# A change to a kernel

A Trainium2 kernel in Tile. Each change is traced through the code before it is run; then its result is given, and at the end why.

## The inputs

From the reference program:

~~~python
D_MODEL = 1024
BATCH = 1
SEQ = 256
DEPTH = 2
CTX_LEN = 256
GRID_W = 64
N_MIXERS = 2
FFN_DIM = 2816
N_FOURIER_GROUPS = 4
FOURIER_GROUP_DIM = D_MODEL // N_FOURIER_GROUPS
RET_HEADS = 4
RET_QK_DIM = D_MODEL // RET_HEADS
RET_V_DIM = 2 * D_MODEL // RET_HEADS
RET_QK_TOTAL = RET_HEADS * RET_QK_DIM
RET_V_TOTAL = RET_HEADS * RET_V_DIM
RET_IN_DIM = 2 * RET_QK_TOTAL + 2 * RET_V_TOTAL
RET_CHUNK = 128
ROPE_BASE = 10000.0
N_MOD = 9
NORM_EPS = 1e-6
N_FOURIER_LAYERS = (DEPTH + N_MIXERS - 1) // N_MIXERS
N_RET_LAYERS = DEPTH // N_MIXERS
D_FF = 2816
HG_DK = 128
HG_HEADS = D_MODEL // HG_DK
HG_DV = D_MODEL // HG_HEADS
HG_WK = HG_HEADS * HG_DK
HG_WV = HG_HEADS * HG_DV
HG_CHUNK = 64
ATT_PATTERNS = ((128, 1), (512, 4), (2048, 16))
ATT_GROUPS = 3
ATT_HEADS = 4
ATT_DH = 128
ATT_W = ATT_GROUPS * ATT_HEADS * ATT_DH
ATT_OUT = ATT_HEADS * ATT_DH
ROPE_THETA = 10000.0
EPS = 1e-6
P_IN = sum(SPLIT_SIZES)
_drawn_inputs = setup_inputs
def setup_inputs(seed=0):
    out = dict(first_inputs(seed))
    for name, value in second_inputs(seed + 1).items():
        if name != "x":
            out[name + "_2"] = value
    return out
def setup_inputs(seed=0):
    import zlib
    import numpy as np
    out = dict(_drawn_inputs(seed))
    spreads = {}
    factors = {'ada_b': 2.926,
     'norm_g': 4.055,
     'four_b': 8.0,
     'hgrn_lb_logits_2': 3.436,
     'attn_q_norm_2': 8.0,
     'attn_k_norm_2': 8.0}
    for name, (base, spread) in spreads.items():
        noise = np.random.default_rng([zlib.crc32(name.encode()), seed]).standard_normal(out[name].shape)
        drawn = base * np.exp(spread * noise) if base else spread * noise
        out[name] = __import__('jax').numpy.asarray(drawn.astype(out[name].dtype))
    for name, factor in factors.items():
        out[name] = (out[name] * factor).astype(out[name].dtype)
    return out
~~~

## The kernel

This version passes the check below. Parts that the changes do not touch are left out, as marked.

~~~python
import numpy as np
from collections import deque
from contextlib import ExitStack
import concourse.bass as bass
import concourse.tile as tile
from concourse import mybir
from concourse._compat import with_exitstack
F32 = mybir.dt.float32
F32R = mybir.dt.float32r
I32 = mybir.dt.int32
U8 = mybir.dt.uint8
AF = mybir.ActivationFunctionType
OP = mybir.AluOpType
# ... lines 14 to 16 left out
KT = 8
N1 = 512
N2 = 256
FF = 2816
FT = FF // 128
EPS = 1e-6
NRAW = 4
NSLOT = 44
NMM = 6
VEC = [("c", 8), ("c_ctx", 8), ("ada_b", 144), ("norm_g", 48), ("final_g", 8), ("four_b", 8),
# ... lines 27 to 34 left out
def const_tables():
# ... lines 36 to 49 left out
    row = np.repeat(np.arange(4, dtype=f), 64)
    col = np.tile(np.arange(64, dtype=f), 4)
    a = np.concatenate([row[:, None] * inv, col[:, None] * inv], axis=1).astype(f)
# ... lines 53 to 74 left out
class Ker:
    def __init__(self, tc, I, out, plan):
        self.tc, self.nc, self.I, self.out = tc, tc.nc, I, out
        self.V, self.A, self.T = self.nc.vector, self.nc.scalar, self.nc.tensor
        self.free = deque(range(NSLOT))
        self.where = {}
        self.peak = 0
        self.plan = plan
        self.asked = []
        self.ndma = self.nspl = self.nget = 0
        self.wget, self.wsplit, self.hold = -1, 0, None
        self.rawt, self.splt = {}, {}
        self.bg = deque()
# ... lines 88 to 93 stand in the diff
        self.raw = ctx.enter_context(tc.tile_pool(name="raw", bufs=NRAW))
        self.wsp = ctx.enter_context(tc.tile_pool(name="wsp", bufs=3))
        self.tmpp = ctx.enter_context(tc.tile_pool(name="tmpp", bufs=4))
        self.ar = ctx.enter_context(tc.tile_pool(name="ar", bufs=1))
        self.stp = ctx.enter_context(tc.tile_pool(name="stp", bufs=2))
        self.psp = ctx.enter_context(tc.tile_pool(name="psp", bufs=NMM, space=PSUM))
        self.pax = ctx.enter_context(tc.tile_pool(name="pax", bufs=8 - NMM, space=PSUM))
    def alloc(self, shape, dt=F32):
        i = self.free.popleft()
# ... lines 103 to 107 left out
    def rel(self, *ts):
        for t in ts:
            i, _ = self.where.pop(id(t))
            self.free.append(i)
    def tmp(self, shape, dt=F32):
        return self.tmpp.tile(shape, dt, name="tmp", tag="tmp")
# ... lines 114 to 117 left out
    def _dma(self, i):
        src, raw = self.plan[i]
        t = self.raw.tile([128, 2048], F32, name="raw", tag="raw")
        n = src.shape[1] * src.shape[2]
        v = t[:, :n].rearrange("p (k c) -> p k c", k=src.shape[1])
        self.nc.sync.dma_start(v, src)
        self.rawt[i] = (t, v, n)
    def _split(self, i):
        src, raw = self.plan[i]
        if raw:
# ... lines 128 to 131 left out
        self.A.activation(wh[:, :n], t[:, :n], AF.Copy)
        self.V.tensor_sub(wl[:, :n], t[:, :n], wh[:, :n].bitcast(F32))
        k = src.shape[1]
# ... lines 135 to 147 left out
    def get(self, src, raw=False):
        self.asked.append((src, raw))
        i = self.nget
        self.nget += 1
        if self.plan is None:
            return (self.nc, self.nc) if not raw else self.nc
        assert self.plan[i] == (src, raw) or str(self.plan[i]) == str((src, raw))
        if not raw:
            self.wget += 1
        self.pump()
        if raw:
            return self.rawt.pop(i)[1]
        return self.splt.pop(i)
    def getw(self, w, k0, k1, c0, c1):
        return self.get(w.rearrange("(k p) m -> p k m", p=128)[:, k0:k1, c0:c1])
    def tick(self):
        if self.urgent:
            f = self.urgent.popleft()
# ... lines 166 to 177 stand in the diff
        while self.pend:
            self.pend.popleft()()
    def mm3(self, ps, ah, al, bh, bl, first, last):
        T = self.T
        T.matmul(ps, ah, bh, start=first, stop=False)
        T.matmul(ps, ah, bl, start=False, stop=False)
        T.matmul(ps, al, bh, start=False, stop=last)
    def split_to(self, h, l, src):
        self.A.activation(h, src, AF.Copy)
# ... lines 187 to 197 stand in the diff
            V.scalar_tensor_tensor(y, a, 1.5, y, OP.add, OP.mult)
        return y
class Split:
    def __init__(self, K, nt, n):
        self.K, self.n, self.per = K, n, 512 // n
        self.hs, self.ls = [], []
        self.grow(nt)
    def grow(self, nt):
        K, n = self.K, self.n
        cnt = -(-nt // self.per)
        self.hs += [K.alloc([128, self.per, n], F32R) for _ in range(cnt)]
        self.ls += [K.alloc([128, self.per, n], F32R) for _ in range(cnt)]
    def h(self, k, a=0, b=None):
        return self.hs[k // self.per][:, k % self.per, a:b or self.n]
    def l(self, k, a=0, b=None):
        return self.ls[k // self.per][:, k % self.per, a:b or self.n]
    def rel(self):
        self.K.rel(*[t for t in self.hs + self.ls if t is not None])
# ... lines 216 to 218 left out
class Many:
    def __init__(self, K, nt, n, dt=F32):
        self.K, self.n, self.per = K, n, 512 // n
        cnt = -(-nt // self.per)
        self.ts = [K.alloc([128, self.per, n], dt) for _ in range(cnt)]
    def __call__(self, k, a=0, b=None):
        return self.ts[k // self.per][:, k % self.per, a:b or self.n]
    def rel(self):
        self.K.rel(*self.ts)
# ... lines 228 to 235 left out
LAT, CTX = slice(0, 256), slice(256, 512)
STREAM = (LAT, CTX)
class Model(Ker):
    def consts(self):
        nc, V = self.nc, self.V
        self.vec = self.cst.tile([128, NVEC], F32, name="vec")
        nc.scalar.dma_start(self.vec, self.I["vecs"])
        self.ident = self.cst.tile([128, 128], F32, name="ident")
        nc.scalar.dma_start(self.ident, self.I["ident"])
        self.x = self.cst.tile([128, KT, N1], F32, name="x")
        self.ada_begin()
        xv = self.I["xT"].rearrange("(k p) t -> p k t", p=128)
        nc.scalar.dma_start(self.x[:, :, LAT], xv[:, :, LAT])
# ... lines 249 to 253 left out
        self.rb = self.cst.tile([128, N2], F32, name="rb")
        self.sqs = self.cst.tile([128, N1], F32, name="sqs")
        self.mod = self.cst.tile([128, 72, 2], F32, name="mod")
        self.ca = self.cst.tile([128, 24, 2], F32, name="ca")
# ... lines 258 to 263 left out
    def v(self, name, off=0, n=8):
        return self.vec[:, VOFF[name] + off:VOFF[name] + off + n]
    def ada_first(self, ch):
        V, A, T = self.V, self.A, self.T
        w = self.I["ada_n"].rearrange("(k p) m -> p k m", p=128)
        pa = self.aux([128, 256])
        for k in range(0, KT, 2):
            r = self.get(w[:, k:k + 2, ch * D:(ch + 1) * D], raw=True)
# ... lines 272 to 276 left out
        sb = self.tmp([128, 256])
        A.activation(sb, pa, AF.Copy)
# ... lines 279 to 281 left out
        bias = self.v("ada_b", 8 * ch).rearrange("p (j i) -> p i j", i=2)
        m = self.mod[:, 8 * ch:8 * ch + 8, :].rearrange("p (j i) s -> p i j s", i=2)
        for s in range(2):
            src = pt.rearrange("p i (j q) -> p i j q", j=4)[:, :, :, s]
            V.tensor_tensor(m[:, :, :, s], src, bias, OP.add)
        self.ada_use(0, ch)
    def ada_use(self, l, ch):
        V = self.V
        g = ch // 3
        if ch % 3 == 1:
            ng = self.v("norm_g", 24 * l + 8 * g)
            for s in range(2):
                V.scalar_tensor_tensor(self.ca[:, 8 * g:8 * g + 8, s], self.mod[:, 8 * ch:8 * ch + 8, s],
                                       1.0, ng, OP.add, OP.mult)
        if ch in (2, 8):
            V.tensor_scalar(self.cm[:, (ch // 8) * 8:(ch // 8) * 8 + 8, :],
                            self.mod[:, 8 * ch:8 * ch + 8, :], 0.5, None, OP.mult)
    def ada_begin(self):
        self.cb = []
        for n in ("c", "c_ctx"):
            t = [self.alloc([128, 512]) for _ in range(2)]
            src = self.I[n + "_row"]
            for i in range(2):
                self.nc.scalar.dma_start(t[i], bass.AP(tensor=src.tensor, offset=src.offset + 512 * i,
                                                       ap=[[0, 128], [1, 512]])
                                         if self.plan is not None else None)
            self.cb.append(t)
        self.bg.append(lambda: [self.A.activation(t, t, AF.Silu) for tt in self.cb for t in tt])
    def ada_steps(self, l, ch):
# ... lines 311 to 340 stand in the diff
            q = sqs
        else:
            q = self.tmp([128, c.stop - c.start])
        if scale is None:
            self.A.activation(q, src, AF.Square)
# ... lines 346 to 353 stand in the diff
                          start=True, stop=True)
        return pc
    def rstd(self, c):
        return self.rsqrt(self.mean_sq(self.sqs[:, c]), 2)
    def bcast(self, pb, r, n):
# ... lines 359 to 365 stand in the diff
        def one():
            st["r"] = self.rstd(c)
        def tiles(d0, d1):
            def f():
                if d0 == 0:
# ... lines 371 to 388 stand in the diff
            e = slice(128 * m, 128 * m + 128)
            self.mm3(ps, wh[:, k - k0, e], wl[:, k - k0, e], X.h(k - j0, c.start, c.stop),
                     X.l(k - j0, c.start, c.stop), first and k == k0, last and k == k1 - 1)
    def gemm_n(self, ps, u, X, tt, k0=0, k1=KT):
        wh, wl = u
        for k in range(k0, k1):
# ... lines 395 to 401 stand in the diff
            G = Gs[f0] = Split(self, f1 - f0, N1)
            for f in range(f0, f1, 2):
                ug = self.getw(wg, 0, KT, 128 * f, 128 * f + 256)
                pg = [self.mm() for _ in range(2)]
                if f == 0:
                    self.hold = self.wget
                    uu = self.getw(wu, 0, KT, 128 * f, 128 * f + 256)
                    pu = [self.mm() for _ in range(2)]
                    for c in STREAM:
                        for u, p in ((ug, pg), (uu, pu)):
                            for m in range(2):
                                self.gemm_t(p[m][:, c], u, H, m, c, 0, KT, True, True)
# ... lines 414 to 416 left out
                    for m in range(2):
                        self.ffn_act(G, m, pg[m], pu[m], N1)
                    continue
                for m in range(2):
                    self.gemm_t(pg[m], ug, H, m, both, 0, KT, True, True)
                    self.tick()
                uu = self.getw(wu, 0, KT, 128 * f, 128 * f + 256)
                for m in range(2):
                    pu = self.mm()
                    self.gemm_t(pu, uu, H, m, both, 0, KT, True, True)
                    self.ffn_act(G, f - f0 + m, pg[m], pu, N1)
                    self.tick()
            self.flush()
        def down(f0, f1):
            G = Gs[f0]
            ks = ((f0, f0 + 5), (f0 + 5, f1)) if f1 - f0 > 8 else ((f0, f1),)
            for mp in range(4):
                pd = [self.mm() for _ in range(2)]
                for k0, k1 in ks:
                    u = self.getw(wd, k0, k1, 256 * mp, 256 * mp + 256)
                    for m in range(2):
                        self.gemm_t(pd[m], u, G, m, both, k0, k1, k0 == f0, k1 == f1, f0)
                        if k1 == f1:
                            self.resid(2 * mp + m, pd[m], gate, both)
                        self.tick()
            G.rel()
        up(0, 10)
        down(0, 10)
# ... lines 445 to 452 stand in the diff
        for s in range(2):
            e = slice(max(c.start, STREAM[s].start), min(c.stop, STREAM[s].stop))
# ... lines 455 to 479 stand in the diff
        n = N2 + 2 if shift else N2
        cx, c = slice(0, n), slice(0, N2)
        for hi, (f0, f1) in enumerate(self.HALVES):
            G = Split(self, f1 - f0, N2)
            for f in range(f0, f1, 2):
                ug = self.getw(wg, 0, KT, 128 * f, 128 * f + 256)
                pg = [self.mm([128, n]) for _ in range(2)]
                for m in range(2):
                    self.gemm_t(pg[m], ug, X, m, cx, 0, KT, True, True)
                    self.tick()
                uu = self.getw(wu, 0, KT, 128 * f, 128 * f + 256)
                for m in range(2):
                    pu = self.mm([128, n])
                    self.gemm_t(pu, uu, X, m, cx, 0, KT, True, True)
                    self.ffn_act(G, f - f0 + m, pg[m], pu, N2, self.rb, shift)
# ... lines 495 to 497 left out
            self.flush()
            km = (f0 + f1) // 2
            for mp in range(4):
                pd = [self.mm([128, N2]) for _ in range(2)]
                for k0, k1 in ((f0, km), (km, f1)):
                    u = self.getw(wd, k0, k1, 256 * mp, 256 * mp + 256)
                    for m in range(2):
                        self.gemm_t(pd[m], u, G, m, c, k0, k1, k0 == f0, k1 == f1, f0)
# ... lines 506 to 510 left out
            G.rel()
    def ffn_act(self, G, f, pg, pu, n, rb=None, shift=False):
        V, A = self.V, self.A
        sg = self.tmp([128, n])
        g = self.tmp([128, n])
# ... lines 516 to 518 left out
        elif shift:
            b = self.stp.tile([128, 2], F32, name="sh", tag="sh", bufs=4)
# ... lines 521 to 523 left out
            A.activation(sg, sg, AF.Silu, bias=b[:, 0:1])
            V.tensor_mul(g, pu[:, :n], rb)
            V.scalar_tensor_tensor(g, g, b[:, 1:2], sg, OP.add, OP.mult)
# ... lines 527 to 531 left out
        A.activation(G.h(f), g, AF.Copy)
        self.flush()
        self.defer(lambda: V.tensor_sub(G.l(f), g, G.h(f).bitcast(F32)))
    def resid_half(self, d, ps):
        self.V.scalar_tensor_tensor(self.x[:, d, LAT], ps, 0.5, self.x[:, d, LAT], OP.mult, OP.add)
    def dft_load(self):
        nc = self.nc
        r1 = [self.alloc([128, 512]) for _ in range(2)]
        r2 = self.alloc([128, 2, 256])
        for i in range(2):
            nc.scalar.dma_start(r1[i], self.I["dft1"][:, i])
        nc.scalar.dma_start(r2, self.I["dft2"])
        h = [self.alloc([128, 512], F32R) for _ in range(2)]
        l = [self.alloc([128, 512], F32R) for _ in range(2)]
        h2, l2 = self.alloc([128, 2, 256], F32R), self.alloc([128, 2, 256], F32R)
        for i in range(2):
            self.split_to(h[i], l[i], r1[i])
        self.split_to(h2, l2, r2)
        self.rel(*r1, r2)
        self.dft = (h, l, h2, l2)
    def fourier(self, H, g_next):
        V, A, T = self.V, self.A, self.T
        th, tl, sh, sl = self.dft
        Ys = [Split(self, 0, N2) for _ in range(2)]
        steps = [(g, s) for s in range(2) for g in range(4)]
        UV = {}
        def one(g, s):
            uh = [self.alloc([128, 512], F32R) for _ in range(2)]
            ul = [self.alloc([128, 512], F32R) for _ in range(2)]
            for tt in range(2):
                ps = self.mm()
                for dt in range(2):
                    k, c = 2 * g + dt, 256 * s + 128 * tt
                    self.mm3(ps, H.h(k, c, c + 128), H.l(k, c, c + 128), th[dt], tl[dt], dt == 0, dt == 1)
# ... lines 566 to 568 left out
            if s == 1:
                H.rel_k(2 * g)
                H.rel_k(2 * g + 1)
# ... lines 572 to 578 left out
                    c = slice(128 * mt, 128 * mt + 128)
                    e = slice(256 + 128 * mt, 384 + 128 * mt)
                    self.mm3(ps, uh[nt][:, c], ul[nt][:, c], th[nt][:, :256], tl[nt][:, :256], nt == 0, False)
                    self.mm3(ps, uh[nt][:, e], ul[nt][:, e], sh[:, nt], sl[:, nt], False, nt == 1)
                k = 2 * g + mt
                self.split_to(Y.h(k), Y.l(k), ps)
                self.tick()
            self.rel(*uh, *ul)
# ... lines 587 to 592 stand in the diff
        two(*steps[-1])
        h, l, h2, l2 = self.dft
        self.rel(*h, *l, h2, l2)
        w = self.I["four_w"][0]
        gate = lambda d, s: self.mod[:, 40 + d, s:s + 1]
        for i in range(2):
            u = self.getw(w, 0, 4, 512 * i, 512 * i + 512)
            for m in range(4):
                ps = self.mm()
                for s, c in enumerate(STREAM):
                    self.gemm_t(ps[:, c], u, Ys[s], m, LAT, 0, 4, True, True)
                self.resid(4 * i + m, ps, gate, slice(0, N1))
                self.tick()
        def evac(d, ps, c):
            s = c.start // 256
            t = self.tmp([128, 256])
            V.tensor_scalar(t, ps, self.v("four_b", d, 1), gate(d, s), OP.add, OP.mult)
# ... lines 610 to 613 left out
        H = self.by_stream(Shift, 4, w, None, g_next, evac)
        for Y in Ys:
            Y.rel()
        return H
    def ret_prep(self):
        nc, V = self.nc, self.V
        self.rr = [self.alloc([128, 2, 256]) for _ in range(2)]
        for i in range(2):
            nc.scalar.dma_start(self.rr[i], self.I["rrope"][:, 2 * i:2 * i + 2])
        self.dist = self.alloc([128, 2, 256])
        nc.scalar.dma_start(self.dist, self.I["dist"])
        src = self.I["ret_decay"]
        t = self.cst.tile([128, 4, 8], F32, name="dec")
        nc.scalar.dma_start(t[:, 0], bass.AP(tensor=src.tensor, offset=src.offset, ap=[[0, 128], [1, 8]])
                            if self.plan is not None else None)
        V.tensor_scalar(t[:, 1], t[:, 0], -1.0, None, OP.mult)
        V.tensor_tensor(t[:, 2], t[:, 0], t[:, 1], OP.max)
        V.tensor_scalar(t[:, 1], t[:, 2], -1.0, None, OP.mult)
        V.tensor_scalar(t[:, 3], t[:, 2], -256.0, None, OP.mult)
        self.dec = t
    def ret_mask(self, hd):
        V, A = self.V, self.A
# ... lines 636 to 639 left out
        t = self.tmp([128, 2, 256])
        V.tensor_scalar(ml, self.dist, 0.0, nd[:, f], OP.max, OP.mult)
        V.tensor_scalar(t, self.dist, 0.0, pd[:, b], OP.min, OP.mult)
# ... lines 643 to 647 left out
        A.activation(mc, self.dist, AF.Exp, bias=nd256[:, f], scale=nd[:, f])
        t2 = self.tmp([128, 2, 256])
        A.activation(t2, self.dist, AF.Exp, bias=nd256[:, b], scale=pd[:, b])
        V.tensor_add(mc, mc, t2)
        return ml, mc
    def rope(self, dst, ps, ct, st):
        V = self.V
        a, b = self.tmp([128, 2, 256]), self.tmp([128, 2, 256])
# ... lines 656 to 661 left out
    def retention(self, H, after):
        V, A, T = self.V, self.A, self.T
        wi, wo = self.I["ret_w_in"][0], self.I["ret_w_out"][0]
        gate = lambda d, s: self.mod[:, 40 + d, s:s + 1]
        def out_proj(hd, O, last):
            for mp in range(2):
                u = self.getw(wo, 4 * hd, 4 * hd + 4, 512 * mp, 512 * mp + 512)
                for m in range(4):
                    ps = self.mm([128, 256])
                    self.gemm_t(ps, u, O, m, LAT, 0, 4, True, True)
                    self.resid(4 * mp + m, ps, gate, LAT)
# ... lines 673 to 677 left out
        for hd in range(4):
# ... lines 679 to 681 left out
            for m in range(2):
                self.gemm_t(pq[m], uq, H, m, LAT, 0, KT, True, True)
# ... lines 684 to 690 left out
            for q in range(2):
# ... lines 692 to 694 left out
                for m in range(2):
                    ps = self.mm([128, 256])
                    self.gemm_t(ps, ug, H, m, LAT, 0, KT, True, True)
# ... lines 698 to 702 left out
            for m in range(2):
                self.gemm_t(pk[m], uk, H, m, slice(0, N1), 0, KT, True, True)
# ... lines 705 to 708 left out
            for m in range(2):
                A.activation(c32[:, m], pk[m][:, 256:], AF.Copy, scale=1.0 / 16)
# ... lines 711 to 715 left out
            def v_unit(q):
# ... lines 717 to 720 left out
                for tt in range(4):
                    ps = self.mm([128, 256])
                    self.gemm_n(ps, uv, H, tt)
# ... lines 724 to 726 left out
            def y_unit(v):
                vh, vl = v
                y = self.alloc([128, 2, 256])
                for e in range(2):
# ... lines 731 to 736 left out
                    A.activation(y[:, e], ps, AF.Copy)
# ... lines 738 to 742 left out
            for s in range(2):
                for jt in range(2):
# ... lines 745 to 748 left out
                    t = self.tmp([128, 256])
# ... lines 750 to 756 left out
            else:
# ... lines 758 to 760 left out
                H.rel()
# ... lines 762 to 769 left out
    def gnorm(self, yr, sg):
        V, A, T = self.V, self.A, self.T
        O = Split(self, 4, 256)
        st = {}
        def s1():
            sm = self.tmp([128, 256])
# ... lines 776 to 779 left out
        def means(src):
            pc = self.aux([128, 2])
            for i in range(2):
                T.matmul(pc[:, i:i + 1], src[:, 128 * i:128 * i + 128], self.oD[:, 1:2], start=True, stop=True)
            return pc
        def s2():
            mu = self.stp.tile([128, 2], F32, name="mu", tag="mu", bufs=2)
            V.tensor_copy(mu, means(st["sm"]))
            st["mu"] = mu
        def s3():
            pb = self.aux([128, 256])
            self.bcast(pb, st["mu"], 256)
            sq = [self.tmp([128, 2, 256]) for _ in range(2)]
            for i in range(4):
                y = yr[i // 2][:, i % 2]
                V.tensor_sub(y, y, pb)
# ... lines 796 to 803 left out
        def s5():
            pb = self.aux([128, 256])
            self.bcast(pb, st["r"], 256)
            for i in range(4):
                y = yr[i // 2][:, i % 2]
                V.tensor_mul(y, y, pb)
# ... lines 810 to 812 left out
        self.urgent.extend([s2, None, s3, None, None, s4, None, s5])
        return O
    def shifted_begin(self, g):
        self.X = Split(self, KT, N2 + 2)
        self.Xg = lambda d: self.ca[:, 8 * g + d, 0:1]
        for d in range(KT):
            b = self.mod[:, 24 * g + d, 0:1].to_broadcast([128, 2])
            self.A.activation(self.X.h(d, N2), b, AF.Copy)
            self.V.tensor_sub(self.X.l(d, N2), b, self.X.h(d, N2).bitcast(F32))
    def final_begin(self):
        V = self.V
        self.X = Split(self, KT, N2)
        self.fg = self.cst.tile([128, 8], F32, name="fg")
        V.tensor_mul(self.fg, self.v("final_g"), self.v("ffn1_norm_2"))
        self.Xg = lambda d: self.fg[:, d:d + 1]
# ... lines 828 to 834 stand in the diff
        def one():
            pc = self.mean_sq(self.sqs[:, LAT])
            p2 = self.mean_sq(self.sq2)
            st["r1"] = r1 = self.rsqrt(pc, 2)
            t = self.stp.tile([128, 2, 2], F32, name="fr", tag="fr", bufs=1)
            V.tensor_mul(t[:, 0], r1, r1)
            V.tensor_mul(t[:, 0], t[:, 0], p2)
            r2 = self.rsqrt(t[:, 0], 2)
            self.rt = t[:, 1]
            V.tensor_mul(self.rt, r1, r2)
            self.rel(self.sq2)
        def two():
            pb = self.aux([128, N2])
            self.bcast(pb, self.rt, N2)
            self.A.activation(self.rb, pb, AF.Copy)
        def three():
            pb = self.aux([128, N2])
            self.bcast(pb, st["r1"], N2)
            for d in range(KT):
                V.scalar_tensor_tensor(self.x[:, d, LAT], self.x[:, d, LAT], self.v("final_g", d, 1), pb,
                                       OP.mult, OP.mult)
        self.urgent.extend([one, two, three])
        return self.X
    def pre_begin(self, name, l):
        self.X = Split(self, KT, N2)
        self.Xg = lambda d: self.v(name, 8 * l + d, 1)
    def pre(self, d):
# ... lines 862 to 869 stand in the diff
        def two():
            pb = self.aux([128, N2])
            self.bcast(pb, self.rt, N2)
            self.A.activation(self.rb, pb, AF.Copy)
        self.urgent.extend([one, two])
        return self.X
    def b2_consts(self):
        nc, V, A = self.nc, self.V, self.A
        self.arope = self.x[:, 6:8, 256:].rearrange("p c (t d) -> p c t d", t=2)
        nc.scalar.dma_start(self.arope, self.I["arope"])
        self.amask = self.cst.tile([128, 2, 3, 128], F32, name="amask")
        nc.scalar.dma_start(self.amask, self.I["amask"])
# ... lines 882 to 884 left out
        for i in range(2):
            nc.scalar.dma_start(t[i], self.I["hmask"][:, 3 * i:3 * i + 3])
# ... lines 887 to 904 left out
        V.tensor_scalar(self.olb, self.lb, -1.0, 1.0, OP.mult, OP.add)
    COLS = dict(hq=0, hf=1024, hi=2048, hg=3072, aq=4096, ak=5632, av=7168, ga=8704, gb=9728)
    MIX = (("H", 0), ("H", 1), ("A", 0), ("H", 2), ("H", 3), ("A", 1), ("G", 0))
    def unit_t(self, X, n, off):
# ... lines 909 to 911 left out
        for m in range(2):
            self.gemm_t(ps[:, m], u, X, m, LAT, 0, KT, True, True)
# ... lines 914 to 923 left out
    def by_r(self, dst, ps):
        self.V.tensor_tensor(dst, ps, self.rb[:, None, :].to_broadcast([128, 2, 256]), OP.mult)
    def mixer(self, l, X):
        V, A, T, I = self.V, self.A, self.T, self.I
        self.w_in = I["w_in_2"][l]
        self.oa = Split(self, 0, N2)
        self.ob = Split(self, 0, N2)
        gq = [self.alloc([128, 3, 128]) for _ in range(2)]
        for i, n in enumerate(("attn_q_norm_2", "attn_k_norm_2")):
            src = self.I[n][l]
            self.nc.scalar.dma_start(gq[i].rearrange("p g d -> p (g d)"),
                                     bass.AP(tensor=src.tensor, offset=src.offset, ap=[[0, 128], [1, 384]])
                                     if self.plan is not None else None)
        self.gq = gq
        for kind, p in self.MIX:
            if kind == "H":
# ... lines 940 to 942 left out
            else:
                self.rel(*gq)
                sg = [Many(self, KT, N2) for _ in range(2)]
# ... lines 946 to 952 left out
        while self.bg:
            self.tick()
        for mp in range(4):
            u = self.getw(I["w_branch_a_2"][l], 0, KT, 256 * mp, 256 * mp + 256)
            ps = self.mm([128, 2, 256])
            for m in range(2):
                self.gemm_t(ps[:, m], u, self.oa, m, LAT, 0, KT, True, True)
            V.tensor_mul(sg[0].ts[mp], sg[0].ts[mp], ps)
        Mg = Split(self, KT, N2)
        for mq in range(2):
            u = self.getw(I["w_branch_b_2"][l], 0, 4, 512 * mq, 512 * mq + 512)
            for h in range(2):
                ps = self.mm([128, 2, 256])
                for m in range(2):
                    self.gemm_t(ps[:, m], u, self.ob, 2 * h + m, LAT, 0, 4, True, True)
# ... lines 968 to 976 left out
        for mp in range(4):
            u = self.getw(I["w_out_2"][l], 0, KT, 256 * mp, 256 * mp + 256)
            for m in range(2):
                ps = self.mm([128, 256])
                self.gemm_t(ps, u, Mg, m, LAT, 0, KT, True, True)
                d = 2 * mp + m
                V.tensor_add(self.x[:, d, :N2], ps, self.x[:, d, :N2])
# ... lines 984 to 986 left out
    def hgrn_in(self, l, p, X):
        V, A = self.V, self.A
        L, S, k, q, v, gt = [self.alloc([128, 2, 256]) for _ in range(6)]
        ps = self.unit_t(X, "hf", 256 * p)
        z = self.tmp([128, 2, 256])
        self.by_r(z, ps)
        A.activation(z, z, AF.Sigmoid)
        for m in range(2):
            d = 2 * p + m
            V.tensor_scalar(z[:, m], z[:, m], self.olb[:, l, d:d + 1], self.lb[:, l, d:d + 1], OP.mult, OP.add)
        V.tensor_scalar(k, z, -1.0, 1.0, OP.mult, OP.add)
# ... lines 998 to 1000 left out
        s = self.tmp([128, 2, 256])
# ... lines 1002 to 1006 left out
        for tt in range(2):
            A.activation(v[:, tt], ps[:, tt], AF.Copy, scale=self.rt[:, tt:tt + 1])
# ... lines 1009 to 1016 left out
    def hgrn_steps(self, p, L, S, k, q, v, gt):
        V, A, T = self.V, self.A, self.T
        LEV = (1, 2, 4, 8, 16, 32, 64, 128)
        st = {}
# ... lines 1021 to 1095 left out
        def out3():
            pb = self.aux([128, 512])
# ... lines 1098 to 1114 left out
    def attn_in(self, l, p, X):
        V, A = self.V, self.A
# ... lines 1117 to 1119 left out
        for kind in range(2):
            for g in range(3):
# ... lines 1122 to 1130 left out
                for tt in range(2):
                    for hd in range(2):
                        jk = self.tmpp.tile([128, 128], F32, name="jk", tag="jk", bufs=2)
# ... lines 1134 to 1152 left out
    def attn_steps(self, p, ss, QR, vv):
        V, A, T = self.V, self.A, self.T
        st = {}
        QT = {}
        def norm():
            rt = self.rt
            w = self.stp.tile([128, 3, 2], F32, name="aw", tag="aw")
            V.tensor_mul(w[:, 0], rt, rt)
            V.tensor_scalar(w[:, 0], w[:, 0], 1.0 / 128, None, OP.mult)
            s4 = ss.rearrange("p k g t h -> p (k g) t h")
            V.tensor_tensor(s4, s4, w[:, 0, None, :, None].to_broadcast([128, 6, 2, 2]), OP.mult)
            y = self.rsqrt(ss.rearrange("p k g t h -> p (k g t h)"), 24)
            y4 = y.rearrange("p (k t h) -> p k t h", k=6, t=2)
            V.tensor_tensor(s4, y4, rt[:, None, :, None].to_broadcast([128, 6, 2, 2]), OP.mult)
            V.tensor_scalar(s4[:, :3], s4[:, :3], 128.0 ** -0.5, None, OP.mult)
        def diag(kind, g):
            def f():
                qr = QR[kind, g]
                V.tensor_tensor(qr, qr, ss[:, kind, g, :, :, None].to_broadcast([128, 2, 2, 128]), OP.mult)
            return f
        def turn(kind, g):
            def f():
                qr = QR.pop((kind, g))
                pt = self.mm([128, 2, 2, 128])
                for hd in range(2):
                    for tt in range(2):
                        T.transpose(pt[:, hd, tt], qr[:, tt, hd], self.ident)
                self.rel(qr)
                t = self.alloc([128, 2, 256])
                A.activation(t, pt.rearrange("p h t q -> p h (t q)"), AF.Copy)
                QT[kind, g] = t
            return f
        BL = ((0, 0, 1), (1, 0, 0), (1, 1, 1))
        def scores(hd):
            def f():
                sm = [self.alloc([128, 3, 128]) for _ in range(3)]
                mx = self.stp.tile([128, 8], F32, name="mx", tag="mx")
                for i, (tb, sb, mk) in enumerate(BL):
                    ps = self.mm([128, 3, 128])
                    for g in range(3):
                        T.matmul(ps[:, g], QT[0, g][:, hd, 128 * tb:128 * tb + 128],
                                 QT[1, g][:, hd, 128 * sb:128 * sb + 128], start=True, stop=True)
                    V.tensor_tensor_reduce(sm[i].rearrange("p g s -> p (g s)"), ps.rearrange("p g s -> p (g s)"),
                                           self.amask[:, mk].rearrange("p g s -> p (g s)"), 1.0, -3e38,
                                           OP.add, OP.max, mx[:, i:i + 1])
                V.tensor_tensor(mx[:, 1:2], mx[:, 1:2], mx[:, 2:3], OP.max)
                V.tensor_scalar(mx[:, 0:2], mx[:, 0:2], -1.0, None, OP.mult)
                st["sm", hd], st["mx", hd] = sm, mx
            return f
        def soft(hd):
            def f():
                sm, mx = st["sm", hd], st["mx", hd]
                for i in range(3):
                    w = sm[i].rearrange("p g s -> p (g s)")
                    tb = min(i, 1)
                    A.activation(w, w, AF.Exp, bias=mx[:, tb:tb + 1], accum_out=mx[:, 3 + i:4 + i])
                V.tensor_add(mx[:, 4:5], mx[:, 4:5], mx[:, 5:6])
                V.reciprocal(mx[:, 6:8], mx[:, 3:5])
                for i in range(3):
                    V.tensor_scalar(sm[i], sm[i], mx[:, 6 + min(i, 1):7 + min(i, 1)], None, OP.mult)
                if hd == 1:
                    self.rel(*QT.values())
            return f
        def turnp(hd):
            def f():
                sm = st.pop(("sm", hd))
                pt = []
                for i, (tb, sb, mk) in enumerate(BL):
                    ps = self.mm([128, 3, 128])
                    for g in range(3):
                        T.transpose(ps[:, g], sm[i][:, g], self.ident)
                    t = self.alloc([128, 3, 128])
                    A.activation(t, ps, AF.Copy)
                    pt.append(t)
                self.rel(*sm)
                st["pt", hd] = pt
            return f
        def outs(hd):
            def f():
                if hd == 0:
                    st["po"] = self.aux([128, 2, 256])
                po, pt = st["po"], st.pop(("pt", hd))
                c = slice(128 * hd, 128 * hd + 128)
                for g in range(3):
                    T.matmul(po[:, hd, :128], vv[g][:, 0, c], pt[0][:, g], start=g == 0, stop=g == 2)
                for g in range(3):
                    for i in (1, 2):
                        T.matmul(po[:, hd, 128:], vv[g][:, i - 1, c], pt[i][:, g],
                                 start=(g == 0 and i == 1), stop=(g == 2 and i == 2))
                self.rel(*pt)
                if hd == 1:
                    self.ob.grow(2)
                    self.split_to(self.ob.hs[p], self.ob.ls[p], po)
                    self.rel(*vv)
# ... lines 1247 to 1254 left out
def small_inputs(inp):
# ... lines 1256 to 1261 left out
    return {"vecs": np.ascontiguousarray(vecs), "xT": np.ascontiguousarray(xT),
# ... lines 1263 to 1265 left out
            "ada_t": np.ascontiguousarray(aw.transpose(0, 2, 1)).reshape(2 * 9 * D, D)}
# ... lines 1267 to 1279 left out
def body(M, stop):
    I, out = M.I, M.out
# ... lines 1282 to 1284 left out
    def w(l, j):
        return I["ffn_w_gate"][l, j], I["ffn_w_up"][l, j], I["ffn_w_down"][l, j]
    M.consts()
    for s in range(2):
        for d in range(KT):
            M.stat(d, STREAM[s])
    H = Split(M, KT, N1)
    steps = M.norm_steps(0, 0, H)
    M.ada_first(0)
    steps[0]()
    M.ada_first(1)
    M.urgent.extend(steps[1:])
    M.drain_urgent()
    M.urgent.extend(M.norm_steps(0, 1, H, gap=1, per=4))
# ... lines 1299 to 1308 stand in the diff
    for l, ch in ((0, 8), (1, 0), (1, 1), (1, 2), (1, 3)):
        M.bg.extend(M.ada_steps(l, ch))
    H = M.ffn2s(H, *w(0, 1), half[1], 0)
    if upto == 2:
# ... lines 1313 to 1325 stand in the diff
            M.shifted = True
            M.shifted_begin(2)
        M.pre(d)
    M.retention(H, after)
    X = M.pre_end()
    if upto == 4:
        return dump()
    M.b2_consts()
    M.final_begin()
    def resid(d, ps):
        M.resid(d, ps, half[1], LAT)
# ... lines 1337 to 1344 left out
    for l in range(2):
        M.pre_begin("mix_norm_2", l)
        def ww(j):
            wi = I[f"ffn{j}_w_in_2"][l]
            return wi[:, :FF], wi[:, FF:], I[f"ffn{j}_w_out_2"][l]
# ... lines 1350 to 1359 left out
        else:
            M.ffn(X, *ww(2), M.resid_half, lambda d: M.nc.sync.dma_start(ov[:, d], M.x[:, d, :N2]))
@with_exitstack
def program(ctx, tc, I, out, stop=None):
    M = Model(Dummy(), I, out, None)
    M.cst = M.raw = M.wsp = M.tmpp = M.ar = M.stp = M.psp = M.pax = Dummy()
    body(M, stop)
    plan = M.asked
    M = Model(tc, I, out, plan)
# ... lines 1369 to 1374 left out
def kernel(**inputs):
# ... lines 1376 to 1379 left out
    I = {n: nc.dram_tensor("in_" + n, a.shape, mybir.dt.from_np(a.dtype), kind="ExternalInput").ap()
         for n, a in arrays.items()}
    out = nc.dram_tensor("out_xT", (D, N2), F32, kind="ExternalOutput").ap()
    with tile.TileContext(nc) as tc:
        program(tc, I, out)
    r = run_bass_kernel_spmd(nc, [{"in_" + n: a for n, a in arrays.items()}], core_ids=[0])
    return np.ascontiguousarray(r.results[0]["out_xT"].T)[None]
~~~

## The check

Each version is built for the chip and then run in the instruction-level simulator with its race detector on. The run must end, and the outputs must be finite and agree with the reference within bounds. A version can fail by a data race, a semaphore race, a deadlock, NaN or inf, wrong values, a read of memory that it has not written, or a refusal by the build. The simulator fills memory that was never written with NaN and refuses most reads of bytes that still belong to an earlier tile. Tile gives a tile its slot at its first write; tiles of one tag take their slots in the order in which the code first writes them, while other ready work may be reordered; a deadlock over slots is found when the kernel is built. The race detector takes semaphore waits and drains, with what follows from them, as order. Queue order serves between TensorE's matmuls and transposes, except in the row-tile case below; on another engine it does not order a compute instruction's write after an earlier compute instruction's read, whatever the distance. It also counts as data races, when nothing orders them, two engines on one PSUM bank and 32-partition quadrant, reads included; two matmuls from different row tiles of one tiling mode into one bank and quadrant; and two Pool instructions in which different Q7 cores both read or both write the same 16 partitions, the cores being counted from each operand's start partition. A wait on an engine's compute instruction covers its earlier compute instructions. Most reads of SBUF or PSUM bytes last written under another tensor's name are refused, padding included.

## Change 1, to the kernel above

~~~diff
--- before.py
+++ after.py
@@ -88,6 +88,7 @@
         self.urgent = deque()
         self.pend = deque()
         self.uid = 0
+        self.quiet = False
     def pools(self, ctx):
         tc = self.tc
         self.cst = ctx.enter_context(tc.tile_pool(name="cst", bufs=1))
@@ -166,12 +167,14 @@
             if f:
                 f()
         elif self.bg:
-            f = self.bg.popleft()
-            if f:
-                f()
+            if not self.quiet:
+                f = self.bg.popleft()
+                if f:
+                    f()
     def drain_urgent(self):
         while self.urgent:
             self.tick()
+        self.quiet = False
     def defer(self, fn):
         self.pend.append(fn)
     def flush(self):
@@ -187,11 +190,11 @@
         self.V.tensor_sub(l, src, h.bitcast(F32))
     def rsqrt(self, ms, n):
         V = self.V
-        t = self.tmpp.tile([128, 4, n], F32, name="nw", tag="nw", bufs=3)
-        w, h, y, a = t[:, 0], t[:, 1], t[:, 2], t[:, 3]
-        V.tensor_scalar(w, ms, EPS, None, OP.add)
-        V.tensor_scalar(y.bitcast(I32), w.bitcast(I32), -0.5, 1597463007.0, OP.mult, OP.add)
-        V.tensor_scalar(h, w, -0.5, None, OP.mult)
+        t = self.tmpp.tile([128, 3, n], F32, name="nw", tag="nw", bufs=3)
+        h, y, a = t[:, 0], t[:, 1], t[:, 2]
+        V.tensor_scalar(h, ms, EPS, -0.5, OP.add, OP.mult)
+        V.tensor_scalar(y.bitcast(I32), h.bitcast(I32), -0.5, float(0x5f3759df - 2 ** 30 - 2 ** 22), OP.mult,
+                        OP.add)
         for _ in range(3):
             V.tensor_mul(a, y, y)
             V.tensor_mul(a, a, h)
@@ -311,30 +314,29 @@
         V = self.V
         ns = 2 if (l == 0 or ch < 5) else 1
         st = {}
-        def part(q):
+        def part(q, j):
             def f():
-                row = 9216 * l + 1024 * ch + 256 * q
-                src = self.I["ada_t"][row:row + 256].rearrange("(j p) k -> p j k", p=128)
-                r = self.get(src, raw=True)
-                if q == 0:
-                    st["a"] = self.stp.tile([128, 8, 2, 2], F32, name="ada", tag="ada", bufs=2)
-                a = st["a"]
-                for j in range(2):
-                    for s in range(ns):
-                        for i in range(2):
-                            jk = self.tmpp.tile([128, 512], mybir.dt.bfloat16, name="jb", tag="jb", bufs=1)
-                            V.scalar_tensor_tensor(jk, r[:, j, 512 * i:512 * i + 512], 1.0, self.cb[s][i],
-                                                   OP.mult, OP.mult,
-                                                   accum_out=a[:, 2 * q + j, s, i:i + 1])
-                if q == 3:
+                if j == 0:
+                    row = 9216 * l + 1024 * ch + 256 * q
+                    src = self.I["ada_t"][row:row + 256].rearrange("(j p) k -> p j k", p=128)
+                    st["r"] = self.get(src, raw=True)
+                    if q == 0:
+                        st["a"] = self.stp.tile([128, 8, 2, 2], F32, name="ada", tag="ada", bufs=2)
+                r, a = st["r"], st["a"]
+                for s in range(ns):
+                    for i in range(2):
+                        jk = self.tmpp.tile([128, 512], mybir.dt.bfloat16, name="jb", tag="jb", bufs=1)
+                        V.scalar_tensor_tensor(jk, r[:, j, 512 * i:512 * i + 512], 1.0, self.cb[s][i],
+                                               OP.mult, OP.mult, accum_out=a[:, 2 * q + j, s, i:i + 1])
+                if q == 3 and j == 1:
                     for s in range(ns):
                         m = self.mod[:, 8 * ch:8 * ch + 8, s]
                         V.tensor_add(m, a[:, :, s, 0], a[:, :, s, 1])
                         V.tensor_add(m, m, self.v("ada_b", 72 * l + 8 * ch))
                     self.ada_use(l, ch)
             return f
-        return [f for q in range(4) for f in (part(q), None, None)]
-    def stat(self, d, c, sqs=None, scale=None):
+        return [f for q in range(4) for f in (part(q, 0), part(q, 1), None)]
+    def stat(self, d, c, sqs=None, scale=None, keep=False):
         src = self.x[:, d, c]
         sqs = self.sqs[:, c] if sqs is None else sqs
         if d == 0:
@@ -346,8 +348,11 @@
         else:
             self.A.activation(q, src, AF.Square, scale=scale)
         if d:
-            self.V.tensor_add(sqs, sqs, q)
+            if not keep:
+                self.flush()
+            self.defer(lambda: self.V.tensor_add(sqs, sqs, q))
     def mean_sq(self, sqs):
+        self.flush()
         pc = self.aux([128, 2])
         for i in range(2):
             self.T.matmul(pc[:, i:i + 1], sqs[:, 128 * i:128 * i + 128], self.oD[:, 0:1],
@@ -359,7 +364,7 @@
         for i in range(n // 128):
             self.T.transpose(pb[:, 128 * i:128 * i + 128], r[:, i:i + 1].to_broadcast([128, 128]),
                              self.ident)
-    def norm_steps(self, g, s, H, gap=2, per=2):
+    def norm_steps(self, g, s, H, wait=0, gap=2, per=2, xa=None):
         V, A = self.V, self.A
         c = STREAM[s]
         st = {}
@@ -371,18 +376,29 @@
                     st["pb"] = self.aux([128, 256])
                     self.bcast(st["pb"], st["r"], 256)
                 for d in range(d0, d1):
+                    sc, b = self.ca[:, 8 * g + d, s:s + 1], self.mod[:, 24 * g + d, s:s + 1]
+                    h, l = H.h(d, c.start, c.stop), H.l(d, c.start, c.stop)
+                    if xa:
+                        t = xa(d)
+                        V.tensor_mul(t, t, st["pb"])
+                        A.activation(h, t, AF.Identity, bias=b)
+                        self.flush()
+                        self.defer(lambda t=t, h=h, l=l, b=b: V.scalar_tensor_tensor(
+                            l, t, b, h.bitcast(F32), OP.add, OP.subtract))
+                        continue
                     t = self.tmp([128, 256])
                     V.tensor_mul(t, self.x[:, d, c], st["pb"])
-                    sc, b = self.ca[:, 8 * g + d, s:s + 1], self.mod[:, 24 * g + d, s:s + 1]
-                    h, l = H.h(d, c.start, c.stop), H.l(d, c.start, c.stop)
                     A.activation(h, t, AF.Identity, scale=sc, bias=b)
-                    V.tensor_scalar(t, t, sc, b, OP.mult, OP.add)
+                    f = self.tmp([128, 256])
+                    V.tensor_scalar(f, t, sc, b, OP.mult, OP.add)
                     self.flush()
-                    self.defer(lambda t=t, h=h, l=l: V.tensor_sub(l, t, h.bitcast(F32)))
+                    self.defer(lambda f=f, h=h, l=l: V.tensor_sub(l, f, h.bitcast(F32)))
                 if d1 == KT:
                     self.flush()
+                    if xa:
+                        xa.rel()
             return f
-        return [one] + [None] * (gap - 1) + [tiles(d, d + per) for d in range(0, KT, per)]
+        return [None] * wait + [one] + [None] * (gap - 1) + [tiles(d, d + per) for d in range(0, KT, per)]
     def gemm_t(self, ps, u, X, m, c, k0, k1, first, last, j0=0):
         wh, wl = u
         for k in range(k0, k1):
@@ -395,7 +411,7 @@
             c0 = 128 * tt
             self.mm3(ps, X.h(k, c0, c0 + 128), X.l(k, c0, c0 + 128), wh[:, k - k0], wl[:, k - k0],
                      k == k0, k == k1 - 1)
-    def ffn2s(self, H, wg, wu, wd, gate, g_next):
+    def ffn2s(self, H, wg, wu, wd, gate, g_next, mid=None, late=(1, 1, 4)):
         both = slice(0, N1)
         Gs = {}
         def up(f0, f1):
@@ -445,8 +461,10 @@
         up(10, 18)
         up(18, 22)
         H.rel()
+        if mid:
+            mid()
         down(10, 18)
-        H = self.by_stream(Gs[18], 18, wd, gate, g_next)
+        H = self.by_stream(Gs[18], 18, wd, gate, g_next, None, late)
         Gs[18].rel()
         return H
     def resid(self, d, ps, gate, c):
@@ -455,25 +473,29 @@
             if e.start < e.stop:
                 self.V.scalar_tensor_tensor(self.x[:, d, e], ps[:, e.start - c.start:e.stop - c.start],
                                             gate(d, s), self.x[:, d, e], OP.mult, OP.add)
-    def by_stream(self, G, f0, w, gate, g_next, evac=None):
+    def by_stream(self, G, f0, w, gate, g_next, evac=None, late=(1, 1, 4)):
         us = [self.getw(w, f0, f0 + 4, 0, 512)]
         self.hold = self.wget
         us.append(self.getw(w, f0, f0 + 4, 512, 1024))
         H = None
+        self.quiet = True
         for s, c in enumerate(STREAM):
+            xa = Many(self, KT, N2)
             for d in range(KT):
                 ps = self.mm([128, 256])
                 self.gemm_t(ps, us[d // 4], G, d % 4, c, f0, f0 + 4, True, True, f0)
                 (evac or (lambda d, ps, c: self.resid(d, ps, gate, c)))(d, ps, c)
                 self.stat(d, c)
+                self.A.activation(xa(d), self.x[:, d, c], AF.Copy, scale=self.ca[:, 8 * g_next + d, s:s + 1])
                 self.tick()
                 if s == 1 and d == 3:
                     self.hold = None
             if s == 0:
                 H = Split(self, KT, N1)
-                self.urgent.extend(self.norm_steps(g_next, 0, H, gap=3))
+                self.urgent.extend(self.norm_steps(g_next, 0, H, 2, 2, xa=xa))
         self.drain_urgent()
-        self.urgent.extend(self.norm_steps(g_next, 1, H, gap=1, per=4))
+        self.quiet = True
+        self.urgent.extend(self.norm_steps(g_next, 1, H, *late, xa=xa))
         return H
     HALVES = ((0, 12), (12, 22))
     def ffn(self, X, wg, wu, wd, resid, after=None, shift=False):
@@ -587,6 +609,7 @@
         for i, (g, s) in enumerate(steps):
             if s == 1 and g == 0:
                 self.drain_urgent()
+                self.quiet = True
             one(g, s)
             if i:
                 two(*steps[i - 1])
@@ -828,7 +851,7 @@
         self.sq2 = self.alloc([128, N2])
     def final_pre(self, d):
         self.pre(d)
-        self.stat(d, LAT, self.sq2, self.v("final_g", d, 1))
+        self.stat(d, LAT, self.sq2, self.v("final_g", d, 1), keep=True)
     def final_end(self):
         V = self.V
         st = {}
@@ -862,8 +885,9 @@
         x, g = self.x[:, d, LAT], self.Xg(d)
         h, l = self.X.h(d, 0, N2), self.X.l(d, 0, N2)
         self.A.activation(h, x, AF.Copy, scale=g)
-        self.V.scalar_tensor_tensor(l, x, g, h.bitcast(F32), OP.mult, OP.subtract)
-        self.stat(d, LAT)
+        self.flush()
+        self.defer(lambda: self.V.scalar_tensor_tensor(l, x, g, h.bitcast(F32), OP.mult, OP.subtract))
+        self.stat(d, LAT, keep=True)
     def pre_end(self):
         def one():
             self.rt = self.rstd(LAT)
@@ -1299,10 +1323,9 @@
     half = [lambda d, s, j=j: M.cm[:, 8 * j + d, s:s + 1] for j in range(2)]
     for ch in range(2, 8):
         M.bg.extend(M.ada_steps(0, ch))
-    H = M.ffn2s(H, *w(0, 0), half[0], 1)
+    H = M.ffn2s(H, *w(0, 0), half[0], 1, M.dft_load, (5, 2, 2))
     if upto == 0:
         return dump()
-    M.dft_load()
     H = M.fourier(H, 2)
     if upto == 1:
         return dump()
@@ -1313,13 +1336,12 @@
         return dump()
     for ch in range(4, 9):
         M.bg.extend(M.ada_steps(1, ch))
-    H = M.ffn2s(H, *w(1, 0), half[0], 1)
+    H = M.ffn2s(H, *w(1, 0), half[0], 1, M.ret_prep, (2, 1, 4))
     while M.bg:
         M.tick()
     M.rel(*M.cb[0], *M.cb[1])
     if upto == 3:
         return dump()
-    M.ret_prep()
     M.shifted = False
     def after(d):
         if not M.shifted:
~~~

### Trace

1. Hunks in order.
- `__init__`, `tick`, `drain_urgent`: new flag `quiet`; background steps stop while it is set, and only `drain_urgent` clears it.
- `rsqrt`: tag `nw` shrinks from 4 to 3 rows; the seed comes from the bits of the negative `h`.
- `ada_steps`: each `part(q)` splits into `part(q, 0)`, `part(q, 1)`; still 12 entries per chunk.
- `stat`: the add into `sqs` is deferred; new `keep`. `mean_sq`: flushes first.
- `norm_steps`: `wait`, `xa`, a separate tmp `f`, release of `xa`.
- `ffn2s`: `mid`, `late`. `by_stream`: `xa` of 4 arena slots per stream, `quiet` set.
- `fourier`: `quiet` set again after its drain.
- `final_pre`: second stat with `keep=True`. `pre`: the write of `X.l` is deferred, stat with `keep=True`.
- `body`: `dft_load` and `ret_prep` move into `mid`.

2. `rsqrt`. Let w = ms + EPS with bits B. Then h = -w/2 has signed bits -2^31 + B - 2^23. Times -0.5 this is 2^30 - B/2 + 2^22. Adding `0x5f3759df - 2 ** 30 - 2 ** 22` gives 1597463007 - B/2, the old seed. The conversion to fp32 rounds by at most some tens of units in an integer near 2^30, harmless before three Newton rounds. `V.scalar_tensor_tensor(y, a, 1.5, y, ...)` with a = h·y² is the old formula. When `ms` is PSUM it is the only PSUM tensor input. This closes.

3. Arena slots, 44 in all. `Split(K, 8, N1)` takes 8 + 8 = 16; `Many(KT, N2)` takes 4; `cb` holds 4. Does `by_stream` after the first ffn overflow? G 8 + cb 4 + dft 6 + xa 4 + H 16 + xa 4 = 42. At `mid`: G[10] 16 + G[18] 8 + cb 4 + dft 9 = 37. Inside `fourier`'s `by_stream`: Ys 16 + cb 4 + xa 4 + H 16 + xa 4 = 44, an exact fit. In the next `up(0, 10)`: H 16 + cb 4 + xa 4 + G 20 = 44, also exact. No overflow shows in the printed lines.

4. `xa` path. `A.activation(xa(d), x, Copy, scale=ca)` gives x·ca; `V.tensor_mul(t, t, st["pb"])` multiplies by the row statistic; h = t + b, and l = (t + b) - h. Values match the old form. The last `tiles` flushes before `xa.rel()`, and the lambda binds t, h, l, b as defaults. Is `xa` rebound under stream 0's steps? `norm_steps` received the object as its argument, so its closure keeps stream 0's tiles. This closes.

5. Deferred stat adds and the four `tmp` slots. In `by_stream`, q of d is read at the next flush, after q of d+1; `fourier`'s evac adds one tmp, so three tiles stand between write and read at most. `final_pre` makes two q per d and the next `pre` flushes before it makes more. In `norm_steps` without `xa`, t and f are two tiles per d and f is read after two more. Up to four live tiles fit. The add of d = 7 is flushed by `mean_sq` at the latest.

6. `quiet` and the modulation chunks. Question: is layer 0's chunk 7 finished when `fourier`'s `by_stream` reads `ca[:, 8 * 2 + d]`? Background at the first `ffn2s`: one Silu entry plus 6 × 12 = 73. Chunk 7 starts at index 61, and `part(3, 1)`, which calls `ada_use(0, 7)`, is index 61 + 9 + 1 = 71, so 72 pops are needed. Printed ticks: up(0,10) for f = 2..8, 16; down(0,10), 4·2·2 = 16; up(10,18), 16; up(18,22), 8; down(10,18), 8; in all 64. Then `self.quiet = True` stops pops in `by_stream`. Its `drain_urgent` is followed by `self.quiet = True`; `fourier` drains and sets it again before any ordinary tick.

7. The f == 0 branch has left-out lines 414 to 416. One tick per `gemm_t` there would add 8 ticks, of which 3 go to the urgent norm steps, giving 69 pops, still short of 72. The exact count depends on unseen lines. On the printed ticks the `ca` columns 16..23 have no writer before `scale=self.ca[:, 8 * g_next + d, s:s + 1]` reads them. Before the change the ticks of `by_stream` and `fourier` supplied the rest. This is a strong fault, qualified by those lines.

8. `while M.bg: M.tick()` after the last `ffn2s` runs with `quiet` True, since `by_stream` ends by setting it. If anything is left in `bg` once `urgent` is empty, the loop never ends. Entries total 73 + 60 + 60 = 193; printed ticks total 3 · 64 = 192. One tick in the left-out branch per pass would empty `bg`. The printed lines do not settle it; a hang while building is possible.

9. `pre`. Before, l was written at once. Now:
`self.defer(lambda: self.V.scalar_tensor_tensor(l, x, g, h.bitcast(F32), OP.mult, OP.subtract))`
and `self.stat(d, LAT, keep=True)` does not flush. Trip d = 0: `pend` holds l(0); stat writes `sqs` directly. Trip d = 1: the flush issues l(0), then l(1) and add 1 are pending. Trip d = 4 is alike, flushing l(3). Trip d = 7: l(6) is issued, and l(7) and add 7 stay pending. Who issues l(7)?

10. `tick` pops only `urgent` or `bg`. `pre_end` only extends `urgent` with `one`, `two`; the flush sits in `mean_sq`, reached through `one` at the next tick. The consumer `ffn` does `getw`, `self.mm`, then `self.gemm_t(pg[m], ug, X, m, cx, 0, KT, True, True)`, and only then `self.tick()`. That gemm, at m = 0, passes k = 7 and reads `X.l(7)` in `T.matmul(ps, ah, bl, ...)`. In `mixer` the first `unit_t` likewise runs its gemm before any tick. Both reads are therefore written in the program ahead of the subtraction that fills l(7).

11. Can another flush come first? `final_end` also only queues `one`, `two`, `three`. `G.rel()` in `ffn` flushes nothing, and the explicit `self.flush()` there stands before the down projection, ahead of `after`. Tails of `retention`, `mixer` and `pump` are left out, but every other deferred low part has its explicit flush printed beside it (`norm_steps` at `d1 == KT`, `ffn` before the down part); no such line is printed for `pre`.

12. What the read meets: for `Split(KT, N2)` two k share a tile, so l(6) has been written but l(7)'s half has not, in an arena slot that earlier tensors used. For the shifted X of width 258 only columns 256 and 257 of l(7) were written by `shifted_begin`. The matmul reads columns that its tile never wrote and that still hold an older tile's bytes. Tile orders accesses as written, so the later subtraction cannot supply them.

13. Ranking. The missing flush of l(7) occurs on every schedule in the printed flow. Met earlier in the program is the chunk 7 read of `ca`, also an unwritten read, qualified by the f == 0 lines. The `while M.bg` hang depends on unseen ticks. The forecast is a read of memory not yet written under its tile.

Verdict before the run: it reads memory that it has not written, or goes out of bounds (chance of passing: 12 in 100).

### Result

The version read memory that it had not written, or went out of bounds.

~~~text
RuntimeError: Attempt to read data for sbuf tensor ca_103 (id: 17) accessed memory that's uninitialized
~~~

## Trying a fix

Steps 6, 7 and 13 hold this fault: `ca_103` is `self.ca`, likely columns 16 to 23. `by_stream` must empty `bg` before its quiet scaled copies; any caller is then covered. The low parts of steps 9 to 12 need a flush in `pre_end` and `final_end`.

~~~diff
--- before.py
+++ after.py
@@ -475,4 +475,7 @@
                                             gate(d, s), self.x[:, d, e], OP.mult, OP.add)
     def by_stream(self, G, f0, w, gate, g_next, evac=None, late=(1, 1, 4)):
+        self.drain_urgent()
+        while self.bg:
+            self.tick()
         us = [self.getw(w, f0, f0 + 4, 0, 512)]
         self.hold = self.wget
@@ -854,4 +857,5 @@
         self.stat(d, LAT, self.sq2, self.v("final_g", d, 1), keep=True)
     def final_end(self):
+        self.flush()
         V = self.V
         st = {}
@@ -890,4 +894,5 @@
         self.stat(d, LAT, keep=True)
     def pre_end(self):
+        self.flush()
         def one():
             self.rt = self.rstd(LAT)
~~~

Every queued modulation chunk is now written before `by_stream` reads `ca`, and no half-done `part` holds its raw tile across the quiet stretch. The drain adds no arena slot, and the urgent queue should be empty there. The two flushes write `l(7)` before its first matmul. The build already completed, so slot totals and the `while M.bg` loop held. Left risk: the raw ring under consecutive gets, or a fault in left-out lines. Chance of passing: 83 in 100.

The patched version passed the check.

The pass confirms that all queued chunks are finished before the scaled copies read them. The patch cures the fault. It gives up the spreading of whatever `bg` still holds at `by_stream`: those steps now run in one block ahead of its weight loads. Emptying the whole queue is more than the chunk needed. The two flushes also had no run of their own, so their need is not proven; the patched version was not run on a chip.

## Why change 1 failed

The deciding rule comes from the message and the code: for most reads, the columns of a tile that are read must be written in program order before the read. In the passing kernel `by_stream` made no scaled copy and read the scale only in the later norm steps, while its own ticks and those of `fourier` still popped background work. A chip would scale by stale bytes and give wrong values (not run).

The trace in hindsight. The forecast was right, and steps 6 and 7 decided it: 72 pops needed, 64 ticks printed, 69 pops with the guessed branch.

Step 7's eight ticks were a guess about left-out lines; the result settles that the pops fell short. Step 8's possible hang also rests on them. It did not occur: the loop runs while the kernel is built, and the failing version got as far as a read in the simulator, so its build had ended. The patched version cannot test this, since its `by_stream` has already emptied `bg`. Step 8's sentence that one tick per pass would empty `bg` is false: `tick` serves `urgent` first, where 3, 4 and 4 entries stand at the start of the three passes, and on the printed lines `quiet` is still set at the start of the second and third. Whether a drain in the left-out lines clears both cannot be seen.

Steps 9 to 12 named a second fault, `X.l(7)` read before its deferred write. It follows from the printed lines only if no left-out line, such as those of `mm` or `pump` or the tail of a caller, flushes first. The failing run stopped at the first message and no run had that fault alone; the patched version cannot have it, because of the flushes in `pre_end` and `final_end`.

To carry over. When a change pauses background work and also adds an earlier read of its results, count queue entries up to the needed write against the pops available before that read. When a write becomes deferred, find the flush that issues the last one before its consumer.
